# A change to a kernel

A Trainium2 kernel in Tile. Each change is traced through the code before it is run; then its result is given, and at the end why.

## The inputs

From the reference program:

~~~python
D_MODEL = 1024
BATCH = 1
SEQ = 1024
DEPTH = 2
GRID_W = 64
CTX_LEN = 256
HEAD_DIM = 64
N_GROUPS = 4
GROUP_W = D_MODEL // N_GROUPS
HEADS_A = GROUP_W // HEAD_DIM
KV_A = HEADS_A // 2
HEADS_B = GROUP_W // HEAD_DIM
KV_B = HEADS_B // 2
D_HYENA = GROUP_W
D_FNET = GROUP_W
FNET_GROUP_DIM = 64
FNET_GROUPS = D_FNET // FNET_GROUP_DIM
WINDOW = 128
BLOCK = 128
ROPE_THETA = 10000.0
HYENA_BANDS = 8
HYENA_EMB = 2 * HYENA_BANDS + 1
HYENA_HIDDEN = 64
HYENA_FAST_DECAY = 0.3
HYENA_SLOW_DECAY = 1.5
HYENA_TARGET = 1e-2
D_FF = ((8 * D_MODEL // 3 + 63) // 64) * 64
PROJ_SIZES = (HEADS_A * HEAD_DIM, KV_A * HEAD_DIM, KV_A * HEAD_DIM,
              HEADS_B * HEAD_DIM, KV_B * HEAD_DIM, KV_B * HEAD_DIM,
              3 * D_HYENA, D_FNET)
D_PROJ = sum(PROJ_SIZES)
DEEPNORM_ALPHA = (2 * DEPTH) ** 0.25
DEEPNORM_BETA = (8 * DEPTH) ** -0.25
LN_EPS = 1e-6
NEG_INF = -1e30
kernel_name = "hybrid_dit_parallel_groups"
~~~

The reference program's inputs, by name, type and shape:

~~~text
x: float32 [1, 1024, 1024]
c: float32 [1, 1024]
ctx: float32 [1, 256, 1024]
c_ctx: float32 [1024]
w_ada: float32 [2, 1024, 6144]
b_ada: float32 [2, 6144]
w_in: float32 [2, 1024, 2048]
sink_a: float32 [2, 4]
q_norm_g: float32 [2, 64]
k_norm_g: float32 [2, 64]
hy_conv_w: float32 [2, 3, 768]
hy_conv_b: float32 [2, 768]
hy_f_w1: float32 [2, 17, 64]
hy_f_b1: float32 [2, 64]
hy_f_freq: float32 [2, 64]
hy_f_w2: float32 [2, 64, 64]
hy_f_b2: float32 [2, 64]
hy_f_w3: float32 [2, 64, 512]
hy_skip: float32 [2, 256]
fnet_w: float32 [2, 256, 256]
fnet_b: float32 [2, 256]
out_norm_g: float32 [2, 1024]
w_out: float32 [2, 1024, 1024]
b_out: float32 [2, 1024]
ln1_g: float32 [2, 1024]
ln1_b: float32 [2, 1024]
ffn_w_up: float32 [2, 1024, 5504]
ffn_b_up: float32 [2, 5504]
ffn_conv_w: float32 [2, 3, 5504]
ffn_conv_b: float32 [2, 5504]
ffn_w_down: float32 [2, 2752, 1024]
ffn_b_down: float32 [2, 1024]
ln2_g: float32 [2, 1024]
ln2_b: float32 [2, 1024]
~~~

## The kernel

This version passes the check below. Parts that the changes do not touch are left out, as marked.

~~~python
import math
from contextlib import ExitStack
import numpy as np
import concourse.bass as bass
import concourse.bass_isa as bass_isa
import concourse.tile as tile
from concourse import mybir
from concourse._compat import with_exitstack
FT = mybir.dt.float32
FR = mybir.dt.float32r
F16 = mybir.dt.float16
BF = mybir.dt.bfloat16
I32 = mybir.dt.int32
AF = mybir.ActivationFunctionType
OP = mybir.AluOpType
AX = mybir.AxisListType
PSUM = bass.MemoryType.PSUM
DRAM = bass.MemoryType.DRAM
D = 1024
L = 1024
LC = 256
NX = 8
NCT = 2
NT = NX + NCT
DFF = 2752
# ... lines 26 to 28 left out
GRP = 3
LAG = 1
TICKS = (3, 3, 1, 1)
RING = 8
DEPTH = 6
FS = (0, 8, 4, 2, 6, 1, 7, 3, 5)
NS = (0, 4, 2, 6, 1, 5, 3, 7)
FM = (2, 2)
# ... lines 37 to 42 stand in the diff
W0 = 7
E4 = "dve"
def bcast(ap, n=128):
    return bass.AP(tensor=ap.tensor, offset=ap.offset, ap=[[0, n]] + [list(d) for d in ap.ap])
class Kernel:
    def __init__(self, ctx, tc, a, dbg=None, upto=None):
        self.ctx, self.tc, self.nc, self.a = ctx, tc, tc.nc, a
        self.dbg = dbg or {}
        self.upto = upto
    def pool(self, name, es=None, bufs=1, space=None, side=None):
        kw = {} if space is None else {"space": space}
        if side:
            kw["side"] = side
        if space is not DRAM:
            kw["reuse_waits"] = "tile"
        return (es or self.ctx).enter_context(self.tc.tile_pool(name=name, bufs=bufs, **kw))
# ... lines 59 to 61 left out
    def pow2(self, bound, pool, name, least=2.0 ** -60, top=15):
        nc = self.nc
        n = bound.shape[1]
# ... lines 65 to 73 left out
    def most(self, mx, sp, name):
        nc = self.nc
        m = sp.tile([128, 2], FT, name=name + "mo")
        if mx.shape[1] > 1:
# ... lines 78 to 81 left out
    def root(self, sums, sp, name):
        nc = self.nc
        m = sp.tile([128, 3], FT, name=name + "rt")
        if sums.shape[1] > 1:
# ... lines 86 to 91 left out
    def split(self, hi, lo, src, scale, lo_eng="dve"):
        nc = self.nc
        if lo_eng == "pool":
            nc.vector.tensor_scalar(src, src, scale, None, op0=OP.mult)
            nc.scalar.activation(hi, src, AF.Copy)
            nc.gpsimd.tensor_tensor(lo, src, hi, op=OP.subtract)
            return
        nc.scalar.activation(hi, src, AF.Copy, scale=scale)
        nc.vector.scalar_tensor_tensor(lo, src, scale, hi, op0=OP.mult, op1=OP.subtract)
    def consts(self):
# ... lines 102 to 111 left out
        self.magic = p.tile([128, 1], FT, name="magic")
        nc.vector.memset(self.magic, 12582912.0)
        self.dram = self.pool("dram", space=DRAM)
        self.seqs = {0: [("x", 16, 0, 0), ("c", 4, 1024, 16)], 1: [("x", 16, 0, 0)]}
        self.KF = {(l, s): self.dram.tile([128, na // 2 + 1, 512], FT, name=f"KF{s}{l}")
                   for l in range(2) for s, na, _, _ in self.seqs[l]}
        self.xd = [self.dram.tile([L + LC, D], FT, name=f"xd{i}") for i in range(2)]
        self.wr = self.pool("wr", bufs=4)
        self.wp = self.pool("wp", bufs=4)
        self.sides = ("left", "right")
# ... lines 122 to 133 left out
    def raw(self, shape):
        t = self.wr.tile([128, 1024], FT, name="wraw")
        return t if shape is None else t.rearrange("p (a b) -> p a b", b=shape)
    def silu_c(self):
# ... lines 138 to 143 left out
        for r in range(2):
            nc.scalar.activation(self.cs[:, :, r], cr[:, r], AF.Silu)
        self.mod = [p.tile([128, 2, 48], FT, name=f"mod{l}") for l in range(2)]
        self.modd = [self.dram.tile([2, 6 * D], FT, name=f"modd{l}") for l in range(2)]
    def adaln(self, l, groups, sp, pp, tag):
        nc, a = self.nc, self.a
        for g in groups:
            bt = sp.tile([128, 512], FT, name="adb", bufs=1)
            nc.gpsimd.memset(bt, 0.0)
            src = a["b_ada"][l, g * 2048:(g + 1) * 2048].rearrange("(j n) -> j n", j=4)
            for j in range(4):
                for r in range(2):
                    nc.sync.dma_start(bt[32 * j + r:32 * j + r + 1, :], src[j:j + 1, :])
            ps = pp.tile([128, 512], FT, name=tag)
            for kt in range(8):
                for i in range(2):
                    w = self.raw(None)
# ... lines 161 to 166 left out
                yield
            row = self.row = sp.tile([128, 512], FT, name="adr", bufs=1)
            nc.vector.tensor_add(row, ps, bt)
            yield
# ... lines 171 to 173 left out
            pt = pp.tile([128, 4, 128], FT, name=tag)
            for i in range(4):
                nc.tensor.transpose(pt[:, i, :], row[:, i * 128:(i + 1) * 128], self.identf)
            for r in range(2):
                dst = self.mod[l][:, r, g * 16:(g + 1) * 16].rearrange("p (j i) -> p i j", j=4)
                nc.vector.tensor_copy(dst, pt.rearrange("p i (j q) -> p i j q", j=4)[:, :, :, r])
            yield
# ... lines 181 to 193 left out
    def normed(self, xn, xt, sp, eng="dve"):
# ... lines 195 to 197 left out
        if eng == "dve":
            nc.vector.tensor_scalar(xn, xt, mu, r, op0=OP.subtract, op1=OP.mult)
        else:
            nc.scalar.activation(xn, xt, AF.Identity, scale=r, bias=mv[:, 4:5])
    def normed_sums(self, xn, xt, sums, sp, tp):
        nc = self.nc
        mv = sp.tile([128, 5], FT, name="mvs")
        if sums.shape[1] == 2:
# ... lines 206 to 209 left out
        nc.scalar.activation(junk, xt, AF.Square, bias=mv[:, 0:1], accum_out=mv[:, 1:2])
# ... lines 211 to 213 left out
        nc.scalar.activation(xn, xt, AF.Identity, scale=mv[:, 3:4], bias=mv[:, 4:5])
# ... lines 215 to 222 left out
    def h_vectors(self, l, half, first=None):
# ... lines 224 to 228 left out
        if first:
            nc.vector.tensor_scalar(v[:, 0], sc, 1.0, first[0], op0=OP.add, op1=OP.mult)
            self.v = nc.vector.tensor_scalar(v[:, 1], sh, first[0], None, op0=OP.mult).ins
            return (v,) + first[1:]
# ... lines 233 to 244 left out
    def turned(self, xns, kt, pp, tag, bufs):
        ps = pp.tile([128, 512], FT, name=tag, bufs=bufs)
# ... lines 247 to 249 left out
    def make_h(self, xns, hh, hl, t0, v, r, tp, pp, tag="hps", bufs=2, dve=False, xT=None):
        nc = self.nc
        n = len(xns) * 128
        for kt in range(8):
            ps = self.turned(xns, kt, pp, tag, bufs) if xT is None else xT[:, kt]
            s, b = v[:, 0, r, kt:kt + 1], v[:, 1, r, kt:kt + 1]
            hi = hh[:, kt, t0:t0 + n]
            nc.scalar.activation(hi, ps[:, :n], AF.Identity, scale=s, bias=b)
# ... lines 258 to 260 left out
            else:
                nc.scalar.activation(tmp[:, :n], ps[:, :n], AF.Identity, scale=s, bias=b)
            e = nc.vector if dve and kt % 2 else nc.gpsimd
            e.tensor_tensor(hl[:, kt, t0:t0 + n], tmp[:, :n], hi, op=OP.subtract)
    def begin(self, l):
        self.p1 = ExitStack()
        side = self.sides[0]
# ... lines 268 to 271 left out
    def start(self):
        nc = self.nc
        self.begin(0)
        self.bgp = self.pool("bgp", self.p2, bufs=3, space=PSUM, side=self.sides[1])
        with ExitStack() as es:
# ... lines 277 to 280 left out
            def norm(t, eng):
                xt = tp.tile([128, D], FT, name="xt", bufs=3)
                nc.sync.dma_start(xt, self.src(0, t))
# ... lines 284 to 289 left out
            for kt in range(8):
                nc.scalar.activation(xT[:, kt], self.turned(xns[:4], kt, self.mp, "hps", 2), AF.Copy)
            for i, _ in enumerate(self.adaln(0, (0,), tp, self.bgp, "bg")):
                if i == W0:
                    self.load_in(0, ORDER[0])
                elif i == 8:
                    first = self.h_first()
            self.hv = self.h_vectors(0, 0, first)
            self.last = self.lw.ins
            with self.tc.issue_after(self.last), self.tc.issue_after(self.v):
# ... lines 300 to 305 left out
    def load_w(self, src, width, p, sp, name, kts=8, act=False):
# ... lines 307 to 309 left out
        else:
            per = 2048 // width
            t = [self.wp.tile([128, 2048], F16, name="w16").rearrange("p (a b) -> p a b", b=width)
                 for _ in range(2 * kts // per)]
# ... lines 314 to 318 left out
        for i in range(n):
            raw = self.raw(width)
            self.lw = nc.sync.dma_start(raw, src[:, i * per:(i + 1) * per])
            if act:
                self.sumsq(mx[:, i:i + 1], raw, hi[:, i * per:(i + 1) * per])
            else:
                nc.vector.tensor_reduce(mx[:, i:i + 1], raw, axis=AX.XY, op=OP.max, apply_absolute_value=True)
            raws.append(raw)
        m2 = self.root(mx, sp, name) if act else self.most(mx, sp, name)
        S, inv = self.pow2(m2, sp, name + "p")
        for i in range(n):
            s = slice(i * per, (i + 1) * per)
# ... lines 331 to 335 left out
    def run(self, out):
        for l in range(2):
            self.l = l
            self.p2 = ExitStack()
            if l == 0:
                self.start()
            else:
                self.bgp = self.pool("bgp", self.p2, bufs=3, space=PSUM, side=self.sides[1])
# ... lines 344 to 350 left out
    def project(self, l):
        nc, a = self.nc, self.a
        A, B = self.sides
        nt = NT if l == 0 else NX
        self.gain_vectors(l)
        d = self.dram
# ... lines 357 to 365 left out
        with ExitStack() as eu:
# ... lines 367 to 375 left out
            pp = self.mp
# ... lines 377 to 459 left out
    def tick(self, n=1):
        while n > 0 and self.bg:
            try:
                next(self.bg[0])
                n -= 1
            except StopIteration:
                self.bg.pop(0)
    def mm3(self, ps, ah, al, bh, bl, ks=range(8)):
# ... lines 468 to 472 left out
    def qkv_chunk(self, l, ch, hh, hl, whi, wlo, sc, zb, tp):
        nc, a = self.nc, self.a
        g, kv = ch // 2, ch % 2
        p, dst, pp = self.cp, self.qkv[g], self.mp
# ... lines 477 to 493 left out
        for t0 in range(0, nq, 4):
# ... lines 495 to 503 left out
            for t in range(t0, t0 + m, 2):
# ... lines 505 to 524 left out
                if t < NX:
                    src = tp.tile([128, 2, 256], FT, name="rope", bufs=1)[:, :, :w]
# ... lines 527 to 537 left out
                else:
                    src = z[:, :, 0:w]
# ... lines 540 to 579 left out
    def attend(self, l):
        nc = self.nc
        A, B = self.sides
        with ExitStack() as es:
            tp = self.pool("atm", es, bufs=2, side=A)
            pt = self.pool("atp", es, space=PSUM, side=A)
            po = self.pool("ato", es, space=PSUM, side=B)
            nt = NT if l == 0 else NX
            self.woe = ExitStack()
            wop = self.pool("wo", self.woe, side=B)
# ... lines 590 to 593 left out
            ap = self.pool("ata", es, side=B)
            ada = [self.adaln(y, (g,), ap, po, "ada") for y, g in ((0, 1), (0, 2), (1, 0), (1, 1), (1, 2))]
            wo = [self.load_wo(l, i, wop) for i in range(2)]
            self.bg = [ada[0], wo[0], ada[1], wo[1]] + ada[2:] if l == 0 else wo
            self.att_main(l, tp, pt, po)
    def att_main(self, l, tp, pt, pq):
# ... lines 600 to 605 left out
        def unit(ch, kv):
            s, d = {}, self.qkv[ch]
            for n, shape in (("qT", [128, 2, nq * 128]), ("kT", [128, NT * 128]), ("k2", [128, NT * 128]),
                             ("qlT", [128, 2, nq * 128]), ("ql", [128, 2, nq, 66]), ("vh", [128, NT, 65]),
                             ("vl", [128, NT, 64])):
                s[n] = tp.tile(shape, F16, name=n)
            hs = slice(2 * kv, 2 * kv + 2)
# ... lines 613 to 620 left out
            s["es"] = tp.tile([128, nq, 2], FT, name="es")
            return s
        def top(ch, h):
# ... lines 624 to 630 left out
            yield
            for t in range(nq):
# ... lines 633 to 639 left out
                for i, (k0, k1) in enumerate(parts):
# ... lines 641 to 650 left out
                    yield
# ... lines 652 to 655 left out
            nc.vector.tensor_scalar(m[:, 1], m[:, 0], al[:, 2:3], None, op0=OP.subtract)
# ... lines 657 to 659 left out
            if ch == 0:
# ... lines 661 to 663 left out
                nc.scalar.activation(s["es"][:, :, j], m[:, 0], AF.Exp, scale=al[:, 0:1])
            yield
            for t0, n in tgroups:
# ... lines 667 to 669 left out
                nc.scalar.activation(qlT[0:66, j, t0 * 128:(t0 + n) * 128], ps[:66, :n].rearrange("p a b -> p (a b)"),
                                     AF.Copy)
# ... lines 672 to 678 left out
        def scores(ch, h, b0, i, k, q0, q1):
# ... lines 680 to 683 left out
            c = slice((q0 - b0) * 128, (q1 - b0) * 128)
            masks = [(b, m) for b, m in ((k - 1, 1), (k + 1, 0)) if q0 <= b < q1] if ch == 0 and k < NX else []
            kb = slice(k * 128, (k + 1) * 128)
            qs = slice(q0 * 128, q1 * 128)
# ... lines 688 to 695 left out
            nc.scalar.activation(p32, ps[:, c], AF.Exp, scale=self.al[ch][:, 0:1])
            if i % 3 == 1:
                nc.scalar.activation(ph[:, c], p32, AF.Copy)
            else:
                nc.vector.tensor_copy(ph[:, c], p32)
            (nc.vector if i % 3 == 2 else nc.gpsimd).tensor_tensor(pl[:, c], p32, ph[:, c], op=OP.subtract)
# ... lines 702 to 712 left out
        def done(po, ch, h, b0, nb):
# ... lines 714 to 716 left out
                nc.vector.tensor_add(d, po[:, :nb, 64], s["es"][:, b0:b0 + nb, h % 2])
# ... lines 718 to 725 left out
            if h == 3:
                to = [self.oT[x][:, 2 * ch:2 * ch + 2, b0 * 128:(b0 + nb) * 128].rearrange("p i (c d) -> p i c d", c=nb)
                      for x in range(2)]
                self.bg.insert(0, self.finish(l, ch, og[ch], b0, nb, tp, pq, "po", to))
                self.tick()
                if (b0, nb) == blocks[-1]:
                    self.dump(f"og{ch}_{l}", og[ch])
        jobs = [(ch, h) for ch in (1, 0) for h in range(4)]
        for _ in top(*jobs[0]):
# ... lines 735 to 745 left out
        for n, (ch, h) in enumerate(jobs):
            ahead = top(*jobs[n + 1]) if n + 1 < len(jobs) else iter(())
            todo = [(b0, nb, keys_of(ch, b0)) for b0, nb in blocks]
            total = sum(len(k) for _, _, k in todo)
            at, steps, most = 0, 0, nq + 2 + NX * (jobs[min(n + 1, 7)][0] + 1)
            for b0, nb, keys in todo:
                blk = [None, ch, h, b0, nb, keys]
                for i, (k, q0, q1) in enumerate(keys):
# ... lines 754 to 759 left out
                    self.tick(TICKS[3])
        drain(0)
        self.tick(1000)
# ... lines 763 to 774 left out
    def finish(self, l, g, o, t0, n, tp, pp, tag, to=None):
        nc = self.nc
        ms = tp.tile([128, 2, 4], FT, name="gms", bufs=2)[:, :, :n]
        if True:
            for t in range(n):
                sq = tp.tile([128, 256], FT, name="gsq", bufs=1)
                nc.scalar.activation(sq, o[:, t0 + t], AF.Square, scale=1.0 / 16, accum_out=ms[:, 0, t:t + 1])
# ... lines 782 to 797 left out
        for t in range(n):
            if True:
                nc.scalar.activation(o[:, t0 + t], o[:, t0 + t], AF.Copy, scale=ms[:, 1, t:t + 1])
            else:
                nc.vector.tensor_scalar(o[:, t0 + t], o[:, t0 + t], ms[:, 1, t:t + 1], None, op0=OP.mult)
        yield
        for i in range(2):
            ps = pp.tile([128, 4, 128], FT, name=tag, bufs=3 if tag == "bg" else 2)
# ... lines 806 to 808 left out
            nc.scalar.activation(to[0][:, i], ps[:, :n], AF.Copy, scale=gs)
            nc.vector.scalar_tensor_tensor(to[1][:, i], ps[:, :n], gs, to[0][:, i], op0=OP.mult, op1=OP.subtract)
# ... lines 811 to 813 left out
    def row_bcast(self, pool, src, name):
        t = pool.tile([128, D], FT, name=name)
        self.nc.sync.dma_start(t, bcast(src))
# ... lines 817 to 820 left out
    def load_wo(self, l, i, p):
# ... lines 822 to 826 left out
        yield
    def out_proj(self, l):
        nc, a = self.nc, self.a
        A, B = self.sides
        nt = NT if l == 0 else NX
        self.h2e = ExitStack()
        h2 = self.pool("h2p", self.h2e, side=A)
        with ExitStack() as es:
            self.H2 = [h2.tile([128, 8, nt * 128], F16, name=n) for n in ("h2h", "h2l")]
            cp = self.pool("oc", es, side=A)
            sp = self.pool("os", es, bufs=4, side=A)
            tp = self.pool("ot", es, bufs=2, side=A)
            xp = self.pool("ox", es, bufs=5, side=A)
            op = self.pool("opp", es, bufs=2, space=PSUM, side=A)
            pp = self.pool("oph", es, bufs=2, space=PSUM, side=B)
            lg, lb = self.row_bcast(cp, a["ln1_g"][l], "rlg"), self.row_bcast(cp, a["ln1_b"][l], "rlb")
            v, self.h2inv, _ = self.h_vectors(l, 1)
# ... lines 844 to 846 left out
            def rows_of(r):
                if r not in rows:
                    g, gb = self.row_bcast(cp, self.modd[l][r, 2 * D:3 * D], "rgate"), cp.tile([128, D], FT, name="rgb")
                    bt = self.raw(None)
# ... lines 851 to 857 left out
            def first(t):
                gate, gb = rows_of(int(t >= NX))
                xt = self.raw(None)
                nc.sync.dma_start(xt, self.src(l, t))
                nc.vector.scalar_tensor_tensor(xt, xt, ALPHA, gb, op0=OP.mult, op1=OP.add)
                ps = op.tile([128, 1024], FT, name="ops")
                c = slice(t * 128, (t + 1) * 128)
# ... lines 865 to 877 left out
            def third(t0, n):
                self.make_h([xns[t] for t in range(t0, t0 + n)], *self.H2, t0 * 128, v, int(t0 >= NX), tp, pp, dve=t0 == 4)
            self.staged([8, 9] * (nt > NX) + list(range(NX)), first, second, third)
        self.woe.close()
    def src(self, l, t):
# ... lines 883 to 886 left out
    def ffn(self, l, out):
        nc, a = self.nc, self.a
        A, B = self.sides
        nt = NT if l == 0 else NX
        nn = nt * 128
        hh, hl = self.H2
        groups = [[21]] + [list(range(i, i + GRP)) for i in range(0, 21, GRP)]
        with ExitStack() as es:
            fp = self.pool("fa", es, side=B)
            acc = fp.tile([128, nt, D], FT, name="acc")
            cv = fp.tile([128, 43, 5], FT, name="cv")
            cb = fp.tile([128, 43], FT, name="cb")
            ed = fp.tile([128, 43, 2], FT, name="ed")
            bt = self.row_bcast(fp, a["ffn_b_down"][l], "bt")
            sp = self.pool("fs", es, bufs=4, side=B)
            gp = self.pool("fg", es, bufs=1, side=B)
# ... lines 903 to 909 stand in the diff
            nc.vector.tensor_add(cb, cv[:, :, 0], cv[:, :, 1])
            nc.vector.tensor_add(cb, cb, cv[:, :, 2])
            nc.vector.tensor_mul(cb, cb, cv[:, :, 4])
# ... lines 913 to 919 stand in the diff
                nc.vector.tensor_scalar(ws[:, 0:3], cv[:, col, 0:3], ws[:, 3:4], None, op0=OP.mult)
                parts = [(pp.tile([128, 1024], FT, name="ux"), 0, L)]
                if nt > NX:
                    parts.append((pp.tile([128, 512], FT, name="uc"), L, LC))
                runs = [(ps[:, o:o + min(512, n)], t0 + o, min(512, n)) for ps, t0, n in parts for o in range(0, n, 512)]
                for rs in ([[r] for r in runs[2:] + runs[:2]] if early else [runs]):
                    for kt in range(8):
                        for w, h, first, last in ((whi, hh, kt == 0, False), (whi, hl, False, False),
# ... lines 928 to 934 stand in the diff
                    nc.vector.scalar_tensor_tensor(d[:, 1:], ps[:, :n - 1], ws[:, 0:1], d[:, 1:],
                                                   op0=OP.mult, op1=OP.add)
                    nc.vector.scalar_tensor_tensor(d[:, :n - 1], ps[:, 1:n], ws[:, 2:3], d[:, :n - 1],
                                                   op0=OP.mult, op1=OP.add)
                    e = d[:, 0:n:n - 1]
                    nc.gpsimd.tensor_tensor(e, e, ed[:, col], op=OP.add)
                return u
            def down(t, ps, half, grp, g, w):
                gh, gl = g[int(t >= nh)]
                c = slice(t % nh * 128, t % nh * 128 + 128)
                hc = slice(half * 512, (half + 1) * 512)
# ... lines 946 to 952 left out
                        nc.tensor.matmul(ps, gh[:64, i, c], w[1][:64, i, hc], start=False, stop=e)
            def add(part, gi, grp, g, w, sc):
                for t in range(part * nh, part * nh + nh):
                    for half in range(2):
                        hc = slice(half * 512, (half + 1) * 512)
                        ps = dp.tile([128, 512], FT, name="dps")
                        down(t, ps, half, grp, g, w)
                        nc.vector.scalar_tensor_tensor(acc[:, t, hc], ps, sc, bt[:, hc] if gi == 0 else acc[:, t, hc],
# ... lines 961 to 987 stand in the diff
                self.allmax(m1[:, 1:2], m1[:, 0:1])
                S, ginv = self.pow2(m1[:, 1:2], sp, "gsp")
                nc.vector.tensor_mul(m1[:, 2:3], ginv, w[2])
                if before:
                    add(1, *before)
                g = []
                for part in range(2):
                    gh = gp.tile([128, GRP, nh * 128], F16, name=f"gh{part}")
                    gl = gp.tile([128, GRP, nh * 128], F16, name=f"gl{part}")
                    g.append((gh, gl))
                    for i, j in enumerate(grp):
                        src = gts[i][:, part * nh * 128:(part + 1) * nh * 128]
                        if j < 21:
                            self.split(gh[:, i], gl[:, i], src, S)
                        else:
                            self.split(gh[:64, i], gh[64:, i], src[:64], S[:64])
                if gi == len(groups) - 1:
# ... lines 1005 to 1010 stand in the diff
                self.begin(1)
                self.hv = self.h_vectors(1, 0)
            rp = self.pool("rc", es, side=B)
            tp = self.pool("rt", es, bufs=2, side=B)
            gate = self.gates(l, 5, rp)
            lg, lb = bt, self.row_bcast(rp, a["ln2_b"][l], "rlb")
            nc.sync.dma_start(lg, bcast(a["ln2_g"][l]))
            sums2 = {}
            def first(t):
                r = int(t >= NX)
                x2, sums = acc[:, t], sp.tile([128, 2], FT, name="rsum")
                xt = self.raw(None)
                nc.sync.dma_start(xt, self.xd[0][t * 128:(t + 1) * 128])
                for half in range(2):
                    hc = slice(half * 512, (half + 1) * 512)
                    ps = dp.tile([128, 512], FT, name="dps")
# ... lines 1027 to 1033 left out
            def second(t):
# ... lines 1035 to 1040 left out
                c = slice(t * 128, (t + 1) * 128)
                nc.sync.dma_start(self.xd[1][c] if l == 0 else out[0, c], x2)
                self.dump(f"x2_{l}_{t}", x2)
# ... lines 1044 to 1052 left out
            self.staged([8, 9] * (nt > NX) + list(range(NX)), first, second, third)
    def staged(self, order, first, second, third):
        late = None
        n = len(order)
        for i in range(n + LAG):
            if i < n:
                first(order[i])
# ... lines 1060 to 1069 left out
    def load_wd(self, l, grp, hl_pool, sp):
# ... lines 1071 to 1076 left out
        for i, j in enumerate(grp):
            k = 128 if j < 21 else 64
            raw = self.raw(None)
            for o in range(0, 128, k):
                nc.sync.dma_start(raw[o:o + k], a["w_down"][l, j * 128:j * 128 + k])
            nc.vector.tensor_reduce(mx[:, i:i + 1], raw, axis=AX.X, op=OP.max, apply_absolute_value=True)
            raws.append(raw)
        S, inv = self.pow2(self.most(mx[:, :n], sp, "wd"), sp, "wdp")
        for i, raw in enumerate(raws):
            self.split(hi[:, i], lo[:, i], raw, S)
# ... lines 1087 to 1097 stand in the diff
        w3 = wp.tile([128, 512], FT, name="w3")
        vec = wp.tile([128, 6], FT, name="vec")
        for s in range(2):
            h = slice(64 * s, 64 * s + 64)
            nc.sync.dma_start(w2[h], a["hy_f_w2"][l])
            nc.sync.dma_start(w3[h], a["hy_f_w3"][l])
            nc.sync.dma_start(vec[h, 0:3], a["k_hyvec"][l])
# ... lines 1105 to 1122 stand in the diff
            for c in range(0, na * 64, 512):
                n = min(512, na * 64 - c)
                z = tp.tile([17, 2, 512], FT, name="z")
                nc.sync.dma_start(z[:, :, :n], a["k_hyz"][:, :, c0 + c:c0 + c + n])
                todo.append((z, hids[s][:, c:c + n], n))
# ... lines 1128 to 1145 stand in the diff
            nc.gpsimd.memset(hz, 0.0)
            nc.vector.tensor_copy(hz[:, 0:1], hid[0:64, 0:1])
            for i in range(na):
                half, j = divmod(i, na // 2)
                h = slice(64 * half, 64 * half + 64)
                ps = pp.tile([128, 512], FT, name="bg")[:, :256]
                nc.tensor.matmul(ps, hid[h, j * 128:(j + 1) * 128], w3[h, half * 256:(half + 1) * 256],
                                 start=True, stop=(i > 0))
                if i == 0:
                    nc.tensor.matmul(ps, hz, w3[0:64, 256:512], start=False, stop=True)
                nc.vector.tensor_mul(KN[s][:, i], ps, KN[s][:, i])
                if i % 2:
                    yield
            nc.vector.tensor_add(KN[s][0:1, 0], KN[s][0:1, 0], sk)
    def filter_spectrum(self, l):
        nc, a = self.nc, self.a
        add, sub = OP.add, OP.subtract
        B = self.sides[1]
        with ExitStack() as es:
# ... lines 1165 to 1180 stand in the diff
                    m = M(i)
                    ps = pp.tile([128, 512], FT, name="bg")
                    self.fwd(V, real, m, tp, ps)
                    kf = tp.tile([128, 512], FT, name="kf", bufs=2)
                    nc.scalar.activation(kf, ps, AF.Copy, scale=(1.0 if real else 2.0) / (128 * na))
                    nc.sync.dma_start(self.KF[l, s][:, c], kf)
                    yield
    def matrices(self, pool, name, src, n, g, bufs):
        m = [None]
        def get(i):
            if i % g == 0:
                k = min(g, n - i)
                m[0] = pool.tile([128, g, 2, 2, 128], FR, name=name, bufs=bufs)
                self.nc.gpsimd.dma_start(m[0][:, :k], src[:, i:i + k])
            return m[0][:, i % g, 0], m[0][:, i % g, 1]
        return get
    def dft16(self, e, o, tp, eng=None):
        nc = self.nc
        r, c1, c3 = math.sqrt(0.5), math.cos(math.pi / 8), math.cos(3 * math.pi / 8)
        add, sub, mul = OP.add, OP.subtract, OP.mult
        tt, st = self.tt, nc.vector.scalar_tensor_tensor
# ... lines 1202 to 1211 left out
        yield 0, V
        V = new()
        tt(V[:, 0], w[:, 0], w[:, 1], sub, eng)
        yield 8, V
# ... lines 1216 to 1218 left out
        yield 4, V
# ... lines 1220 to 1225 left out
        yield 2, V
# ... lines 1227 to 1229 left out
        yield 6, V
# ... lines 1231 to 1245 left out
        for i, (u, v) in enumerate(((1, 7), (3, 5))):
# ... lines 1247 to 1249 left out
            yield u, V
# ... lines 1251 to 1253 left out
            yield v, V
    def rot(self, F, x, y, c1, c3, tp, flip=False):
        nc = self.nc
        t = tp.tile([128, 2, 256], FT, name="rt")
        nc.scalar.activation(t[:, 0], y, AF.Copy, scale=c3)
        nc.vector.scalar_tensor_tensor(F[:, 0], x, c1, t[:, 0], op0=OP.mult, op1=OP.add)
        nc.scalar.activation(t[:, 1], x if flip else y, AF.Copy, scale=c3 if flip else c1)
        if flip:
            nc.vector.scalar_tensor_tensor(F[:, 1], y, c1, t[:, 1], op0=OP.mult, op1=OP.subtract)
        else:
            nc.vector.scalar_tensor_tensor(F[:, 1], x, c3, t[:, 1], op0=OP.mult, op1=OP.subtract)
    def dft4(self, e, o, tp, eng=None):
        for c, op in ((0, OP.add), (2, OP.subtract)):
            V = tp.tile([128, 2, 256], FT, name="V", bufs=2)
            self.tt(V[:, 0], e[:, 0], e[:, 1], op, eng)
            yield c, V
# ... lines 1270 to 1272 left out
        yield 1, V
    def fwd(self, v, real, M, sp, ps, bufs=2):
# ... lines 1275 to 1278 left out
        if real:
            nc.scalar.activation(hi[:, 1], v[:, 0], AF.Copy)
# ... lines 1281 to 1287 left out
        nc.scalar.activation(hi[:, 1:3], v, AF.Copy)
        nc.scalar.activation(hi[:, 0], v[:, 1], AF.Copy, scale=-1.0)
        nc.vector.tensor_sub(lo[:, 1:3], v, hi[:, 1:3].bitcast(FT))
        nc.scalar.activation(lo[:, 0], lo[:, 2].bitcast(FT), AF.Copy, scale=-1.0)
        n = 0
        for i, r in ((0, slice(1, 3)), (1, slice(0, 2))):
# ... lines 1294 to 1306 left out
    def hyena(self, l, oc):
        nc, a = self.nc, self.a
        add, sub, mul = OP.add, OP.subtract, OP.mult
        tt = self.tt
        pp = self.bgp
        with ExitStack() as es:
            tp = self.pool("hyt", es, side=self.sides[1])
            for s, na, _, _ in self.seqs[l]:
                h = na // 2
# ... lines 1316 to 1318 left out
                def back(i, c, real, ps):
                    T = N(i)
# ... lines 1321 to 1330 left out
                    nc.scalar.activation(hi[:, 0:2], P, AF.Copy)
                    tt(lo[:, 0:2], P, hi[:, 0:2].bitcast(FT), sub)
                    if not real:
                        nc.scalar.activation(hi[:, 2], P[:, 0], AF.Copy, scale=-1.0)
                        nc.scalar.activation(lo[:, 2], lo[:, 0].bitcast(FT), AF.Copy, scale=-1.0)
                    yield
                    qs = pp.tile([128, 2, 256], FT, name="bg")
                    self.inv(hi, lo, real, T, qs.rearrange("p a b -> p (a b)"))
                    n = 1 if real else 2
                    nc.scalar.activation(Q[:, c, :n], qs[:, :n], AF.Copy)
                    yield
# ... lines 1342 to 1344 left out
                for i, (c, V) in enumerate((self.dft16 if na == 16 else self.dft4)(u, u, tp)):
                    real = c in (0, h)
                    m = M(i)
                    ps = pp.tile([128, 2, 256], FT, name="bg")
                    self.fwd(V, real, m, tp, ps.rearrange("p a b -> p (a b)"), VB)
                    yield from late
                    late = back(i, c, real, ps)
                yield from late
                y = oc[:, t0:t0 + h]
                if na == 16:
# ... lines 1355 to 1361 left out
                while self.x0d is None:
                    yield
# ... lines 1364 to 1369 left out
            for t0 in range(0, NT if l == 0 else NX, 4):
                yield
                yield from self.finish(l, 2, oc, t0, min(4, (NT if l == 0 else NX) - t0), tp, pp, "bg")
    def idft16(self, y, Q, tp, eng=None):
        nc = self.nc
        r, c1, c3 = math.sqrt(0.5), math.cos(math.pi / 8), math.cos(3 * math.pi / 8)
        add, sub, mul = OP.add, OP.subtract, OP.mult
        tt, st = self.tt, nc.vector.scalar_tensor_tensor
# ... lines 1378 to 1395 left out
        nc.scalar.activation(x[:, 1], F[:, 0], AF.Copy, scale=r)
        nc.scalar.activation(x[:, 3], F[:, 1], AF.Copy, scale=-r)
# ... lines 1398 to 1431 left out
    def fnet(self, l):
        nc, a = self.nc, self.a
        add, sub, mul = OP.add, OP.subtract, OP.mult
        tt, st = self.tt, nc.vector.scalar_tensor_tensor
        r = math.sqrt(0.5)
        nt = NT if l == 0 else NX
        pp = self.bgp
        with ExitStack() as es:
            wp = self.pool("fnw", es, side=self.sides[1])
            tp = wp
            dc = wp.tile([128, 2, 64], FT, name="dc")
            nc.sync.dma_start(dc, a["k_dft64"])
            fw = wp.tile([128, 2, 256], FT, name="fw")
            nc.sync.dma_start(fw, a["fnet_w"][l].rearrange("(k p) n -> p k n", k=2))
            fb = wp.tile([128, 256], FT, name="fb")
            nc.sync.dma_start(fb, bcast(a["fnet_b"][l]))
            wh = wp.tile([128, 2, 512], FR, name="fwh")
            wl = wp.tile([128, 2, 512], FR, name="fwl")
            for kt in range(2):
                ps = pp.tile([128, 512], FT, name="bg")
                for g in range(2):
                    h = slice(64 * g, 64 * g + 64)
                    for i in range(2):
                        nc.tensor.matmul(ps[h, i * 256:(i + 1) * 256], dc[h, i], fw[h, kt], start=True, stop=True)
                nc.scalar.activation(wh[:, kt], ps, AF.Copy)
                nc.vector.tensor_sub(wl[:, kt], ps, wh[:, kt].bitcast(FT))
            yield
            zfh = wp.tile([128, 2, nt * 128], FR, name="f1")
            zfl = wp.tile([128, 2, nt * 128], FR, name="f2")
            nc.sync.dma_start(zfh.bitcast(FT), self.zfd[0])
            nc.sync.dma_start(zfl.bitcast(FT), self.zfd[1])
            Y = wp.tile([128, nt, 2, 256], FT, name="Y")
            for t in range(nt):
                ps = pp.tile([128, 512], FT, name="bg")
                c = slice(t * 128, (t + 1) * 128)
# ... lines 1467 to 1471 left out
                nc.scalar.activation(Y[:, t].rearrange("p a b -> p (a b)"), ps, AF.Copy)
                if t % 2:
                    yield
            od = wp.tile([128, nt, 256], FT, name="f1")
            O = wp.tile([128, 4, 2, 256], FT, name="f2")
# ... lines 1477 to 1479 left out
            def slot(V, c, t0, na):
                if na == NCT:
# ... lines 1482 to 1486 left out
                nc.scalar.activation(hi, V, AF.Copy)
                tt(lo, V, hi.bitcast(FT), sub, nc.gpsimd)
                MH, ML = m
                yield
                ps = pp.tile([128, 512], FT, name="bg")[:, :256]
# ... lines 1492 to 1496 left out
                st(od[:, t0 + c], ps, 1.0 / math.sqrt(na * 128 * 64), fb, op0=mul, op1=add)
# ... lines 1498 to 1502 left out
            Z = Y[:, 0:8]
            tt(O, Z[:, 0:4], Z[:, 4:8], sub)
            tt(Z[:, 0:4], Z[:, 0:4], Z[:, 4:8], add)
            A, B, X, T = Z[:, 4:6], Z[:, 6:8], Z[:, 0:2], Z[:, 2:4]
# ... lines 1507 to 1534 left out
            for t0 in range(0, nt, 4):
                yield
                n = min(4, nt - t0)
                c0, c1, na = (0, L, NX) if t0 < NX else (L, L + LC, NCT)
# ... lines 1539 to 1549 left out
def host_consts():
# ... lines 1551 to 1557 left out
    row, col = (t // 64).astype(f), (t % 64).astype(f)
# ... lines 1559 to 1591 left out
def host_layout(inp):
# ... lines 1593 to 1608 left out
    up = inp["ffn_w_up"].reshape(2, 8, 128, 2, DFF)
# ... lines 1610 to 1638 left out
~~~

## The check

Each version is built for the chip and then run in the instruction-level simulator with its race detector on. The run must end, and the outputs must be finite and agree with the reference within bounds. A version can fail by a data race, a semaphore race, a deadlock, NaN or inf, wrong values, a read of memory that it has not written, or a refusal by the build. The simulator fills memory that was never written with NaN and refuses most reads of bytes that still belong to an earlier tile. Tile gives a tile its slot at its first write; tiles of one tag take their slots in the order in which the code first writes them, while other ready work may be reordered; a deadlock over slots is found when the kernel is built.

## Change 1, to the kernel above

~~~diff
--- before.py
+++ after.py
@@ -37,6 +37,7 @@
 HM = (1, 2)
 SM = (2, 2)
 VB = 2
+FA = 1
 GV = (6, 7)
 LV = ()
 ORDER = (6, 5, 4, 7, 2, 3, 0, 1)
@@ -903,7 +904,7 @@
             wd = self.pool("fwd", es, bufs=2, side=B)
             dp = self.pool("fdp", es, bufs=2, space=PSUM, side=B)
             eup = es.enter_context(ExitStack())
-            tp = self.pool("ft", eup, bufs=3, side=A)
+            tp = self.pool("ft", eup, bufs=2, side=A)
             g3 = self.pool("fg3", eup, bufs=4, side=A)
             pp = self.pool("fp", eup, bufs=2, space=PSUM, side=A)
             nc.sync.dma_start(cv, a["k_ffcv"][l])
@@ -913,7 +914,7 @@
             nc.vector.tensor_add(cb, cb, cv[:, :, 3])
             for i in range(2):
                 nc.vector.scalar_tensor_tensor(ed[:, :, i], cv[:, :, 2 * i], -1.0, cv[:, :, 4], op0=OP.mult, op1=OP.mult)
-            def up(col, src, early=False):
+            def up(col, src, pool, early=False):
                 whi, wlo, winv = self.load_w(src, 128, None, sp, "up")
                 ws = sp.tile([128, 4], FT, name="ws")
                 nc.vector.tensor_mul(ws[:, 3:4], winv, self.h2inv)
@@ -928,7 +929,7 @@
                                                   (wlo, hh, False, kt == 7)):
                             for o, t0, n in rs:
                                 nc.tensor.matmul(o, w[:, kt], h[:, kt, t0:t0 + n], start=first, stop=last)
-                u = tp.tile([128, nn], FT, name="u")
+                u = pool.tile([128, nn], FT, name="u")
                 for ps, t0, n in parts:
                     d = u[:, t0:t0 + n]
                     nc.scalar.activation(d, ps[:, :n], AF.Identity, scale=ws[:, 1:2], bias=cb[:, col:col + 1])
@@ -961,27 +962,29 @@
                                                        op0=OP.mult, op1=OP.add)
             nh = nt // 2
             before = None
+            self.bg = [self.filter_ahead(1, self.pool("fha", es, side=B), dp)] if l == 0 else []
             for gi, grp in enumerate(groups):
                 gts = []
                 mx = sp.tile([128, GRP], FT, name="gmx")
                 for i, j in enumerate(grp):
-                    g32 = g3.tile([128, nn], FT, name="g32")
                     k = 128
                     if j < 21:
-                        ua = up(2 * j, a["w_up"][l, j, :, :, 0:128])
-                        ug = up(2 * j + 1, a["w_up"][l, j, :, :, 128:256])
-                        nc.scalar.activation(ua, ua, AF.Silu)
-                        nc.vector.tensor_mul(g32, ua, ug)
+                        g32 = up(2 * j, a["w_up"][l, j, :, :, 0:128], g3)
+                        ug = up(2 * j + 1, a["w_up"][l, j, :, :, 128:256], tp)
+                        nc.scalar.activation(g32, g32, AF.Silu)
+                        nc.vector.tensor_mul(g32, g32, ug)
                     else:
                         k = 64
-                        ua = up(42, a["w_upl"][l], True)
+                        g32 = up(42, a["w_upl"][l], g3, True)
                         ug = tp.tile([128, nn], FT, name="u")
-                        nc.scalar.activation(ug[0:64], ua[64:128], AF.Copy)
-                        nc.scalar.activation(ua[0:64], ua[0:64], AF.Silu)
-                        nc.vector.tensor_mul(g32[0:64], ua[0:64], ug[0:64])
+                        nc.scalar.activation(ug[0:64], g32[64:128], AF.Copy)
+                        nc.scalar.activation(g32[0:64], g32[0:64], AF.Silu)
+                        nc.vector.tensor_mul(g32[0:64], g32[0:64], ug[0:64])
                         nc.vector.memset(mx[:, i:i + 1], 0.0)
                     nc.vector.tensor_reduce(mx[:k, i:i + 1], g32[:k], axis=AX.X, op=OP.max, apply_absolute_value=True)
                     gts.append(g32)
+                    if gi >= FA:
+                        self.tick()
                 w = self.load_wd(l, grp, wd, sp)
                 m1 = sp.tile([128, 3], FT, name="gm1")
                 nc.vector.tensor_reduce(m1[:, 0:1], mx[:, :len(grp)], axis=AX.X, op=OP.max)
@@ -1005,6 +1008,7 @@
                     break
                 before = gi, grp, g, w, m1[:, 2:3]
                 add(0, *before)
+            self.tick(1000)
             eup.close()
             self.h2e.close()
             if l == 0:
@@ -1087,11 +1091,8 @@
         return hi, lo, inv
     def tt(self, out, x, y, op, eng=None):
         (eng or self.nc.vector).tensor_tensor(out, x, y, op=op)
-    def hyena_filter(self, l, KN, es, pp):
+    def filter_weights(self, l, wp):
         nc, a = self.nc, self.a
-        B = self.sides[1]
-        wp = self.pool("hfw", es, side=B)
-        tp = self.pool("hft", es, bufs=2, side=B)
         w1 = wp.tile([17, 64], FT, name="w1")
         nc.sync.dma_start(w1, a["hy_f_w1"][l])
         w2 = wp.tile([128, 64], FT, name="w2")
@@ -1105,18 +1106,66 @@
         nc.vector.tensor_scalar(vec[:, 3:4], vec[:, 2:3], 1.0 / (2 * math.pi), None, op0=OP.mult)
         for b in range(2):
             nc.vector.tensor_mul(vec[:, 4 + b:5 + b], vec[:, b:b + 1], vec[:, 3:4])
-        def sine(ps, dst, b):
-            n = dst.shape[1]
-            x = tp.tile([128, 512], FT, name="sx")[:, :n]
-            m = tp.tile([128, 512], FT, name="sm")[:, :n]
-            nc.scalar.activation(x, ps, AF.Identity, scale=vec[:, 3:4], bias=vec[:, 4 + b:5 + b])
-            nc.scalar.activation(m, x, AF.Identity, bias=self.magic)
-            nc.vector.scalar_tensor_tensor(x, m, 12582912.0, x, op0=OP.subtract, op1=OP.subtract)
-            nc.scalar.activation(dst, x, AF.Sin, scale=-6.283185)
-        with self.tc.issue_after(self.last):
-            for s, na, _, d0 in self.seqs[l]:
-                for i in range(0, na, 4):
-                    nc.sync.dma_start(KN[s][:, i:i + 4], a["k_hydec"][:, d0 + i:d0 + i + 4])
+        sk = wp.tile([1, 256], FT, name="sk")
+        nc.sync.dma_start(sk, a["hy_skip"][l][None])
+        return w1, w2, w3, vec, sk
+    def hidden(self, w, lay, z, hid, ps, x, m):
+        nc = self.nc
+        w1, w2, _, vec, _ = w
+        for i in range(2):
+            h = slice(64 * i, 64 * i + 64)
+            if lay == 0:
+                nc.tensor.matmul(ps[h], w1, z[:, i], start=True, stop=True)
+            else:
+                nc.tensor.matmul(ps[h], w2[h], hid[h], start=True, stop=True)
+        nc.scalar.activation(x, ps, AF.Identity, scale=vec[:, 3:4], bias=vec[:, 4 + lay:5 + lay])
+        nc.scalar.activation(m, x, AF.Identity, bias=self.magic)
+        nc.vector.scalar_tensor_tensor(x, m, 12582912.0, x, op0=OP.subtract, op1=OP.subtract)
+        nc.scalar.activation(hid, x, AF.Sin, scale=-6.283185)
+    def filter_ahead(self, l, wp, dp):
+        nc, a = self.nc, self.a
+        w = self.filter_weights(l, wp)
+        w3, sk = w[2], w[4]
+        hid = wp.tile([128, 1024], FT, name="hid")
+        self.KE = self.dram.tile([128, 2, 8, 256], FT, name=f"KE{l}")
+        for c in (0, 512):
+            z = self.raw(512)[:17]
+            nc.sync.dma_start(z, a["k_hyz"][:, :, c:c + 512])
+            for lay in range(2):
+                t = self.raw(512)
+                self.hidden(w, lay, z, hid[:, c:c + 512], dp.tile([128, 512], FT, name="dps"), t[:, 0], t[:, 1])
+                yield
+        hz = wp.tile([64, 128], FT, name="hz")
+        nc.gpsimd.memset(hz, 0.0)
+        nc.vector.tensor_copy(hz[:, 0:1], hid[0:64, 0:1])
+        for j in range(0, 8, 2):
+            k = self.raw(256).rearrange("p (h q) c -> p h q c", h=2)
+            for h in range(2):
+                nc.sync.dma_start(k[:, h], a["k_hydec"][:, 8 * h + j:8 * h + j + 2])
+            for q in range(2):
+                ps = dp.tile([128, 512], FT, name="dps")
+                for h in range(2):
+                    o, r = ps[:, h * 256:(h + 1) * 256], slice(64 * h, 64 * h + 64)
+                    first = h == 0 and j + q == 0
+                    nc.tensor.matmul(o, hid[r, (j + q) * 128:(j + q + 1) * 128], w3[r, h * 256:(h + 1) * 256],
+                                     start=True, stop=not first)
+                    if first:
+                        nc.tensor.matmul(o, hz, w3[0:64, 256:512], start=False, stop=True)
+                nc.vector.tensor_mul(k[:, :, q], ps.rearrange("p (h c) -> p h c", h=2), k[:, :, q])
+            if j == 0:
+                nc.vector.tensor_add(k[0:1, 0, 0], k[0:1, 0, 0], sk)
+            e = self.raw(256).rearrange("p (h q) c -> p h q c", h=2)
+            self.tt(e[:, 0], k[:, 0], k[:, 1], OP.add)
+            self.tt(e[:, 1], k[:, 0], k[:, 1], OP.subtract)
+            nc.sync.dma_start(self.KE[:, :, j:j + 2], e)
+            yield
+    def hyena_filter(self, l, KN, es, pp):
+        nc, a = self.nc, self.a
+        B = self.sides[1]
+        wp = self.pool("hfw", es, side=B)
+        tp = self.pool("hft", es, bufs=2, side=B)
+        w = self.filter_weights(l, wp)
+        w3, sk = w[2], w[4]
         hids = {s: wp.tile([128, na * 64], FT, name="hid" + s) for s, na, _, _ in self.seqs[l]}
         todo = []
         for s, na, c0, _ in self.seqs[l]:
@@ -1128,18 +1177,10 @@
                 if len(todo) == 2 or c + n == na * 64:
                     for lay in range(2):
                         for z, hid, n in todo:
-                            ps = pp.tile([128, 512], FT, name="bg")
-                            for i in range(2):
-                                h = slice(64 * i, 64 * i + 64)
-                                if lay == 0:
-                                    nc.tensor.matmul(ps[h, :n], w1, z[:, i, :n], start=True, stop=True)
-                                else:
-                                    nc.tensor.matmul(ps[h, :n], w2[h], hid[h], start=True, stop=True)
-                            sine(ps[:, :n], hid, lay)
+                            x, m = [tp.tile([128, 512], FT, name=q)[:, :n] for q in ("sx", "sm")]
+                            self.hidden(w, lay, z[:, :, :n], hid, pp.tile([128, 512], FT, name="bg")[:, :n], x, m)
                             yield
                     todo = []
-        sk = wp.tile([1, 256], FT, name="sk")
-        nc.sync.dma_start(sk, a["hy_skip"][l][None])
         for s, na, _, _ in self.seqs[l]:
             hid = hids[s]
             hz = wp.tile([64, 128], FT, name="hz" + s)
@@ -1165,16 +1206,22 @@
             pp = self.bgp
             kp = self.pool("flk", es, side=B)
             KN = {s: kp.tile([128, na, 256], FT, name="KN" + s) for s, na, _, _ in self.seqs[l]}
-            with ExitStack() as e2:
-                yield from self.hyena_filter(l, KN, e2, pp)
+            if l == 0:
+                with ExitStack() as e2:
+                    yield from self.hyena_filter(l, KN, e2, pp)
+            else:
+                nc.sync.dma_start(KN["x"].rearrange("p (h j) c -> p h j c", h=2), self.KE)
             tp = self.pool("flt", es, side=B)
             for s, na, _, _ in self.seqs[l]:
                 k = KN[s]
                 self.dump(f"kn{s}_{l}", k)
                 h = na // 2
-                o = tp.tile([128, h, 256], FT, name="o" + s)
-                self.tt(o, k[:, :h], k[:, h:], sub)
-                self.tt(k[:, :h], k[:, :h], k[:, h:], add)
+                if l == 0:
+                    o = tp.tile([128, h, 256], FT, name="o" + s)
+                    self.tt(o, k[:, :h], k[:, h:], sub)
+                    self.tt(k[:, :h], k[:, :h], k[:, h:], add)
+                else:
+                    o = k[:, h:]
                 M = self.matrices(tp, "M", a["k_mf"], h + 1, *FM)
                 for i, (c, V) in enumerate((self.dft16 if na == 16 else self.dft4)(k, o, tp)):
                     real = c in (0, h)
~~~

### Trace

1. The diff, hunk by hunk.
 - A constant `FA = 1` is added.
 - Pool `ft` goes from `bufs=3` to `bufs=2`. `g3` stays at 4.
 - `up` takes a pool, so tag `u` now exists in `ft` and in `fg3`.
 - `self.bg` gets `filter_ahead(1, ...)` in layer 0, with a new pool `fha` on side B and PSUM tag `dps`. The product is formed in place in `g32`, and `self.tick()` runs after each unit from group 1.
 - `self.tick(1000)` comes before `eup.close()`.
 - `hyena_filter` is split into `filter_weights`, `hidden`, `filter_ahead` (which uses `raw` slots and the DRAM tile `KE1`) and a shorter `hyena_filter`. The `sine` helper and the `k_hydec` loads into `KN[s]` are removed.
 - `hyena_filter` calls `hidden`, and `sk` moves into `filter_weights`.
 - `filter_spectrum` branches on `l`. Layer 1 loads `KN["x"]` from `self.KE` and uses `o = k[:, h:]`.

2. Do four slots of `u` in `fg3` suffice? A group holds three `g32` tiles in `gts`, the last of them read by the splits after `load_wd`. The fourth slot takes the first tile of the next group. The second tile of that group needs the first slot, whose last reader is `self.split(gh[:, i], gl[:, i], src, S)`, written earlier in program order. The splits write `gh0`, `gl0`, `gh1` and `gl1` in `fg`, with `bufs=1`. Part 0 was read by `add(0, *before)` and part 1 by `add(1, *before)`, both emitted before their new writes. No later instruction is needed to free a slot.

3. Does `ft` with two slots suffice? Each unit takes one `ug` there, freed by `tensor_mul(g32, g32, ug)`. For `[21]`, `up` writes to `g3`, and the extra `ug` gets `g32[64:128]` by activation before `Silu` overwrites rows 0 to 63. The rows are disjoint. Multiplying in place reads and writes the same elements at the same positions, which is not the shifted overlap that the Trainium skill warns about for the Vector engine. This closes.

4. Is the generator on `self.bg` completed? It yields 2 × 2 = 4 times in the hidden layers and 4 times for `j` = 0, 2, 4, 6, eight in all. Groups 1 to 7 give 21 ticks, and the first group `[21]` gives none since `gi >= FA` is 0 >= 1. The generator therefore ends in the ninth tick, and `self.tick(1000)` finds an empty list. For layer 1 the list is `[]`.

5. Can the `wr` ring of four stall? In the first trip `z = self.raw(512)[:17]` is [17, 2, 512], filled whole by `k_hyz[:, :, 0:512]`. `t` takes another slot, and both its halves are written by `hidden` before they are read. After the yield, `up` takes raw slots while `z` has no reader left once layer 0 of the MLP is issued; lay 1 reads only `hid`. In the `j` loop `k` and `e` begin and end between two yields. Thus at most two of the four slots are held by the generator at once, and none waits for later work.

6. Are the `filter_ahead` operands and their contents sound? `hid[:, c:c + 512]` is [128, 512] and `ps` one bank of 512 fp32. `ps[h]` with `h` = 0:64 and 64:128 takes different quadrants of that bank. The trip at `j = 0, q = 0` makes two regions of 256 columns. For `h = 0` the pair is `start=True, stop=False` followed by `hz` with `start=False, stop=True`, so the group is closed before `h = 1` starts with its own `start=True` in the same bank. The Trainium skill says a `first_mm` clears bits and not data, so the finished first sum stays. The last trip, `j = 6, q = 1`, reads `hid[r, 896:1024]`, the end of the tile.

7. Who writes `k` before `tensor_mul(k[:, :, q], ps..., k[:, :, q])`? The two DMAs `nc.sync.dma_start(k[:, h], a["k_hydec"][:, 8 * h + j:8 * h + j + 2])` cover `h` = 0 and 1 with q = 0, 1, that is 4 × 256 = 1024 columns. The decay data is there. For `j = 6`, columns 6:8 and 14:16 match index i = 8h + j + q. Then `e` holds sum and difference, and `self.KE[:, :, j:j + 2]` gets all of 0:8 over four trips. The layer 1 load into `KN["x"]` as `(h j)` puts sums in 0:8 and differences in 8:16, as the branch expects.

8. The same question for layer 0: who writes `KN[s]` there? Before the change `hyena_filter` held

 `with self.tc.issue_after(self.last):` / `for s, na, _, d0 in self.seqs[l]:` / `nc.sync.dma_start(KN[s][:, i:i + 4], a["k_hydec"][:, d0 + i:d0 + i + 4])`.

 All four lines of that block carry a minus. The new `hyena_filter` goes straight from `w3, sk = w[2], w[4]` to `hids`, `todo` and the `z` loop.

9. Could the load stand in an unchanged or hidden line? The hunk is `-1105,18 +1106,66`, so its last old line 1122 becomes new 1171. The next hunk starts at old 1128 and new 1177, the same offset of 49, so nothing is inserted between. That hunk ends at old 1145 and new 1186, offset 41, and the next starts at 1165 and 1206, again 41. In between stand the printed `hz` lines, the loop and the head of `filter_spectrum`, none of which loads `KN`. In `filter_spectrum` the layer 0 branch only enters `hyena_filter`, and the sole new `KN` DMA is in the `else`.

10. First access in layer 0: `KN = {s: kp.tile([128, na, 256], ...)}` allocates "x" with na = 16 and "c" with na = 4. The first trip is i = 0 for "x": matmuls fill `ps`, then `nc.vector.tensor_mul(KN[s][:, i], ps, KN[s][:, i])` takes `KN["x"][:, 0]` as its second input. No instruction has written that tile. The middle trip i = 8 and the last i = 15 read `KN["x"][:, 8]` and `[:, 15]` in the same way, and "c" does so for 0 to 3. The bytes are untouched (NaN) or belong to whichever tile used that side B space earlier.

11. Does anything else supply the decay? `hidden` writes `hid`; `filter_weights` writes `w1`, `w2`, `w3`, `vec` and `sk`. `k_hydec` is read elsewhere only in `filter_ahead`, into a raw tile of layer 1. The suspicion stands on every schedule.

12. Would a space refusal come earlier? `fha` adds 256 + 256 + 2048 + 24 + 1024 + 4096 + 512 = 8216 bytes before padding, and `ft` gives back 1280 × 4 = 5120. Net growth is about 3 KiB, and the total cannot be formed from the printed lines.

13. Weighing: the FFN slots, the tick count, PSUM groups and `KE` layout close. The certain fault is the layer 0 spectrum, which needs `KN` before the first FFN matters. The forecast is a read of never-written (or foreign) bytes at the first `tensor_mul` on `KN["x"][:, 0]`; NaN in the outputs would be only its consequence. A space refusal is the weaker alternative.

Verdict before the run: it reads memory that it has not written, or goes out of bounds (chance of passing: 3 in 100).

### Result

The version read memory that it had not written, or went out of bounds.

~~~text
RuntimeError: Attempt to read data for sbuf tensor KNx_680 (id: 129) accessed memory that's uninitialized
~~~

## Trying a fix

Steps 8 to 10 found it: `KNx_680` is tile `KNx`, layer 0's `KN["x"]`, first read by `nc.vector.tensor_mul(KN[s][:, i], ps, KN[s][:, i])`. The repair must supply the removed `k_hydec` loads for both sequences; `hyena_filter` keeps them layer 0 only, still behind `self.last`.

~~~diff
--- before.py
+++ after.py
@@ -1167,4 +1167,8 @@
         w = self.filter_weights(l, wp)
         w3, sk = w[2], w[4]
+        with self.tc.issue_after(self.last):
+            for s, na, _, d0 in self.seqs[l]:
+                for i in range(0, na, 4):
+                    nc.sync.dma_start(KN[s][:, i:i + 4], a["k_hydec"][:, d0 + i:d0 + i + 4])
         hids = {s: wp.tile([128, na * 64], FT, name="hid" + s) for s, na, _, _ in self.seqs[l]}
         todo = []
~~~

Four loads fill all 16 blocks of `KN["x"]` and one fills the 4 of `KN["c"]`, before every multiplication that reads them. No tile or byte of space is added, and the build already got past allocation. What remains is a fault that the early stop hid: the in-place FFN product, the `raw` ring under `filter_ahead`, or the order and layout of `KE1`. Their counts and indices close on the printed lines, so a pass is likely. Chance of passing: 88 in 100.

The patched version failed with a data race.

~~~text
PsumBankConflict: PSUM bank conflict (core 0): PE WRITE(dps_11887) and the earlier PE WRITE(dps_11887) both use PSUM bank 6, partitions 0-31, and nothing orders them: the earlier instruction is PE instruction #11080 and engine PE is only synchronized with PE instructions through #10792. PSUM collision: two Tensor Engine matmuls from different row tiles (stationary operands at SBUF partitions 0 and 64, tiling mode 64x128) write the same PSUM bank quadrant (partitions 0-127 and 0-127) without ordering. The PE array runs different row tiles of one tiling mode concurrently; on trn2 this is NRT error 1004 (PSUM_COLLISION) at 4 or more fp32 columns per matmul and silently wrong sums at 1-2 columns. Order the two with a semaphore wait, or put them on different banks. (neuron-cc's scheduler fences such pairs, in a pass concourse does not run; Tile serializes the accesses to each PSUM bank.)
[cut]
~~~

### A second try, on top of the first

The uninitialized read is gone; its stop had hidden a second fault. The message names two PE writes to one tile, `dps_11887`, in bank 6, from stationary operands at SBUF partitions 0 and 64. In the `j` loop of `filter_ahead`, `hid[r, ...]` starts at 0 for `h = 0` and at 64 for `h = 1`. Both write all 128 partitions of the same `ps`, in columns 0:256 and 256:512. Disjoint columns do not help, since a collision goes by bank and quadrant, and Tile leaves two PE accesses to queue order. The change's packed `ps` set it off; `hyena_filter` takes one tile per `i`. A repair must give each row tile its own bank. In `hidden`, layer 1 also uses both row tiles, but `ps[h]` keeps them in different quadrants.

~~~diff
--- before.py
+++ after.py
@@ -1144,7 +1144,6 @@
                 nc.sync.dma_start(k[:, h], a["k_hydec"][:, 8 * h + j:8 * h + j + 2])
             for q in range(2):
-                ps = dp.tile([128, 512], FT, name="dps")
                 for h in range(2):
-                    o, r = ps[:, h * 256:(h + 1) * 256], slice(64 * h, 64 * h + 64)
+                    o, r = dp.tile([128, 512], FT, name="dps")[:, :256], slice(64 * h, 64 * h + 64)
                     first = h == 0 and j + q == 0
                     nc.tensor.matmul(o, hid[r, (j + q) * 128:(j + q + 1) * 128], w3[r, h * 256:(h + 1) * 256],
@@ -1152,5 +1151,5 @@
                     if first:
                         nc.tensor.matmul(o, hz, w3[0:64, 256:512], start=False, stop=True)
-                nc.vector.tensor_mul(k[:, :, q], ps.rearrange("p (h c) -> p h c", h=2), k[:, :, q])
+                    nc.vector.tensor_mul(k[:, h, q], o, k[:, h, q])
             if j == 0:
                 nc.vector.tensor_add(k[0:1, 0, 0], k[0:1, 0, 0], sk)
~~~

Each half now has its own `dps` tile of one bank, read by its own multiplication. Reuse of either of the two slots waits for that Vector read, which itself waits for the matmuls. The `hz` matmul stays in row tile 0 with the sum it completes. No space is added, and each tile is released without later work. The remaining risk is a hidden fault in the `KE1` round trip or in layer 1's spectrum, whose indices agree as printed. Chance of passing: 88 in 100.

The patched version passed the check.

The last try cures the fault: each `h` writes its own `dps` tile, and the Vector read orders the reuse of its slot. It gives up the packed bank and the joint product of each `q`; `FA`, the ticks, `KE1` and the in-place product stay. The pass is of both patches together; the patched version was not run on a chip. The second try says that a repair must give each row tile its own bank, which is too strict: as the first try's message says, a semaphore wait that orders the two matmuls would also do.

## Why change 1 failed

Two rules decide the case. The first comes from the check and its message: bytes must be written before they are read. Before the change, the `k_hydec` loads in `hyena_filter` met it on both layers. The change gave layer 1 another writer, `self.KE`, and left layer 0 none.

The second is the PSUM rule of the Trainium skill: two matmuls from different row tiles of one tiling mode may not write one bank and quadrant at the same time, even in disjoint columns, and nothing in the chip arbitrates. Queue order alone does not keep them apart. The old filter loop was protected because each `i` had a PSUM tile of its own, read by one product, so a bank held sums from one row tile until the Vector engine had read them.

A chip could be harmed by either fault (not run). It would multiply the layer 0 filter by whatever those SBUF bytes held, because no instruction brings the decay table in. The packed bank could collide, with status 1004 at this width of 256 fp32 columns.

The trace in hindsight. The forecast was right, by the real cause. Step 8 decided it by asking who writes `KN[s]`; step 9 excluded an unseen loader with offsets 49, 49, then 41, 41, which recount correctly, and step 10 named the reader. The 8 yields, 21 ticks and 8216 bytes also recount.

Step 6 has a gap, and step 13 took over its result by counting the PSUM groups as closed. Step 6 tests accumulation bits, and which row tile each matmul comes from is not asked. The first try's run showed that this was a second fault, hidden while the first one stopped the simulator. Its forecast of 88 looked for hidden faults in the FFN product, the `raw` ring and `KE1`, and missed it as well.

The results settle step 12's doubt: the build did not refuse for space.

To carry over. When a helper is split and its setup lines move, take each deleted DMA and find the line that now writes the same tile on every branch that still reads it, here layer 0's `KN`. When its matmuls are packed into one PSUM bank, check also which partitions each stationary operand starts at and which quadrants its output takes: closed accumulation groups do not keep two row tiles apart in one quadrant. Different banks, different quadrants or a wait between the two do.
